# A change to a kernel

A Trainium2 kernel in Tile. Each change is traced through the code before it is run; then its result is given, and at the end why.

## The inputs

From the reference program:

~~~python
D_MODEL = 1024
BATCH = 1
SEQ = 512
DEPTH = 2
HEAD_DIM = 64
N_HEADS_A = 12
N_KV_A = 4
IDX_HEADS = 8
IDX_DIM = 64
IDX_ROPE_DIM = 32
TOPK_MAX = 256
DIL_PATTERNS = ((128, 1), (512, 4), (2048, 16))
HEADS_PER_DIL = 4
N_MEM_HEADS = 4
MEM_TOKENS = 256
D_FF = ((8 * D_MODEL // 3 + 255) // 256) * 256
BLK = 128
ROPE_THETA = 10000.0
EPS = 1e-6
NEG = -1e30
A_SIZES = (N_HEADS_A * HEAD_DIM, N_KV_A * HEAD_DIM, N_KV_A * HEAD_DIM,
           IDX_HEADS * IDX_DIM, IDX_DIM, IDX_HEADS, N_MEM_HEADS * HEAD_DIM)
A_IN = sum(A_SIZES)
A_OUT = (N_HEADS_A + N_MEM_HEADS) * HEAD_DIM
B_SIZES = (HEADS_PER_DIL * HEAD_DIM,) * (3 * len(DIL_PATTERNS)) + (N_MEM_HEADS * HEAD_DIM,)
B_IN = sum(B_SIZES)
B_OUT = (HEADS_PER_DIL + N_MEM_HEADS) * HEAD_DIM
kernel_name = 'hybrid_dsa_dilated_decoder'
_drawn_inputs = setup_inputs
def setup_inputs(seed: int = 0) -> dict:
    key = jax.random.key(seed)
    ks = jax.random.split(key, 24)
    f32 = jnp.float32
    def dense(k, fi, fo):
        return jax.random.normal(k, (fi, fo), f32) * fi ** -0.5
    def gain(k):
        return 1.0 + 0.02 * jax.random.normal(k, (D_MODEL,), f32)
    x = jax.random.normal(ks[0], (BATCH, SEQ, D_MODEL), f32)
    mem = jax.random.normal(ks[1], (BATCH, MEM_TOKENS, D_MODEL), f32)
    offs = jax.random.randint(ks[2], (BATCH, 1), 0, 1024, dtype=jnp.int32)
    positions = (jnp.arange(SEQ, dtype=jnp.int32)[None, :] + offs).astype(jnp.int32)
    return {
        'x': x, 'mem': mem, 'positions': positions,
        'l0_norm_mix': gain(ks[3]), 'l0_norm_mem': gain(ks[4]),
        'l0_w_in': dense(ks[5], D_MODEL, A_IN),
        'l0_w_mem_kv': dense(ks[6], D_MODEL, 2 * N_MEM_HEADS * HEAD_DIM),
        'l0_w_out': dense(ks[7], A_OUT, D_MODEL),
        'l0_norm_ffn': gain(ks[8]),
        'l0_w_gate_up': dense(ks[9], D_MODEL, 2 * D_FF),
        'l0_w_down': dense(ks[10], D_FF, D_MODEL),
        'l1_norm_mix': gain(ks[11]), 'l1_norm_mem': gain(ks[12]),
        'l1_w_in': dense(ks[13], D_MODEL, B_IN),
        'l1_w_mem_kv': dense(ks[14], D_MODEL, 2 * N_MEM_HEADS * HEAD_DIM),
        'l1_w_out': dense(ks[15], B_OUT, D_MODEL),
        'l1_norm_ffn': gain(ks[16]),
        'l1_w_gate_up': dense(ks[17], D_MODEL, 2 * D_FF),
        'l1_w_down': dense(ks[18], D_FF, D_MODEL),
        'final_norm': gain(ks[19]),
    }
def setup_inputs(seed=0):
    import zlib
    import numpy as np
    out = dict(_drawn_inputs(seed))
    spreads = {}
    factors = {'l0_norm_mix': 2.796,
     'l0_norm_mem': 8.0,
     'l0_norm_ffn': 3.72,
     'l1_norm_mix': 8.0,
     'l1_norm_mem': 8.0,
     'l1_norm_ffn': 12.265,
     'final_norm': 8.024}
    for name, (base, spread) in spreads.items():
        noise = np.random.default_rng([zlib.crc32(name.encode()), seed]).standard_normal(out[name].shape)
        drawn = base * np.exp(spread * noise) if base else spread * noise
        out[name] = __import__('jax').numpy.asarray(drawn.astype(out[name].dtype))
    for name, factor in factors.items():
        out[name] = (out[name] * factor).astype(out[name].dtype)
    return out
~~~

## The kernel

This version passes the check below. Parts that the changes do not touch are left out, as marked.

~~~python
import itertools
import math
import concourse.bass as bass
import concourse.tile as tile
import numpy as np
from concourse import mybir
F32 = mybir.dt.float32
F32R = mybir.dt.float32r
BF16 = mybir.dt.bfloat16
I32 = mybir.dt.int32
AF = mybir.ActivationFunctionType
ALU = mybir.AluOpType
AX = mybir.AxisListType
D = 1024
KT = D // 128
S = 512
NT = S // 128
MEM = 256
DFF = 2816
FT = DFF // 128
HD = 64
EPS = 1e-6
NEG = -1e30
GONE = -3e38
THETA = 10000.0
PAIRS0 = [(0, 3), (1, 4), (2, 5), (6, 9), (7, 10), (8, 11)]
IDX_ORDER = list(range(0, 16)) + list(range(32, 48)) + list(range(16, 32)) + list(range(48, 64))
DOWN_K = [(0, 8), (8, 16), (16, 22)]
def _cut(x, bits):
    q = 2.0 ** (bits - math.frexp(x)[1])
    return math.floor(x * q) / q
TWO_PI_1 = _cut(2 * math.pi, 10)
TWO_PI_2 = _cut(2 * math.pi - TWO_PI_1, 10)
TWO_PI_3 = 2 * math.pi - TWO_PI_1 - TWO_PI_2
def _split2(nc, hi, lo, src, lo_engine):
    nc.scalar.copy(hi, src)
    lo_engine.tensor_tensor(out=lo, in0=src, in1=hi.bitcast(F32), op=ALU.subtract)
def _weave(a, b, na=1, nb=1):
    live = True
    while live:
        live = False
        for g, n in ((a, na), (b, nb)):
            for _ in range(n):
                if next(g, g) is not g:
                    live = True
class _Trunk:
    def __init__(self, tc, io, pools):
        self.tc, self.nc, self.io = tc, tc.nc, io
        self.cst, self.act, self.wp, self.ps, self.dram = pools
        self.nps = 0
    def slot(self, name, dt=F32R):
        return self.act.tile([128, 512], dt, tag="s", bufs=20, name=name)
    def big(self, name, dt=F32R):
        return self.act.tile([128, 2048], dt, tag="big", bufs=10, name=name)
    TEMPS = {"raw": 6, "t": 2, "o": 2}
    def tmp(self, tag, dt=F32):
        return self.act.tile([128, 512], dt, tag=tag, bufs=self.TEMPS[tag], name=tag)
    def col(self, tag, n, bufs=4):
        return self.act.tile([128, n], F32, tag=tag, bufs=bufs, name=tag)
    BANKS = {"acc": 2, "S": 3, "T": 2, "O": 1}
    def psum(self, tag):
        return self.ps.tile([128, 512], F32, tag=tag, bufs=self.BANKS[tag], name="ps" + tag)
    RING = ["acc", "S", "T", "S", "acc", "T", "S", "O"]
    def psum_any(self):
        self.nps += 1
        return self.psum(self.RING[self.nps % 8])
    def constants(self):
        nc, c = self.nc, self.cst
        self.ones = c.tile([128, 128], F32, name="ones")
        nc.vector.memset(self.ones, 1.0)
        self.ident = c.tile([128, 128], F32, name="ident")
        nc.gpsimd.affine_select(out=self.ident, in_=self.ones, pattern=[[-1, 128]], compare_op=ALU.is_equal,
                                fill=0.0, base=0, channel_multiplier=1)
        self.half_pi = c.tile([128, 1], F32, name="half_pi")
        nc.vector.memset(self.half_pi, math.pi / 2)
    def masks(self):
        nc, c = self.nc, self.cst
        zero = self.tmp("t")
        nc.vector.memset(zero[:, :128], 0.0)
        u = self.tmp("o")
        nc.gpsimd.affine_select(out=u[:, :128], in_=zero[:, :128], pattern=[[1, 128]], compare_op=ALU.is_ge,
                                fill=NEG, base=0, channel_multiplier=-1)
        nc.gpsimd.affine_select(out=u[:, 128:256], in_=zero[:, :128], pattern=[[-1, 128]], compare_op=ALU.is_ge,
                                fill=NEG, base=0, channel_multiplier=1)
        self.window = c.tile([128, 2, 128], BF16, name="window")
        nc.vector.tensor_copy(self.window.rearrange("p a b -> p (a b)"), u[:, :256])
        self.causal = self.window[:, 1]
        di = self.tmp("t", I32)
        nc.gpsimd.iota(di[:, :128], pattern=[[-1, 128]], base=128, channel_multiplier=1)
        nc.vector.tensor_scalar(di[:, :128], di[:, :128], 3, None, op0=ALU.bitwise_and)
        nc.vector.tensor_copy(u[:, 256:384], di[:, :128])
        nc.vector.tensor_scalar(u[:, 256:384], u[:, 256:384], 0.0, NEG, op0=ALU.is_gt, op1=ALU.mult)
        self.strided = c.tile([128, 2, 128], BF16, name="strided")
        nc.vector.tensor_copy(self.strided[:, 0], u[:, 128:256])
        nc.vector.tensor_tensor(out=self.strided[:, 1], in0=u[:, 256:384], in1=u[:, 128:256], op=ALU.add)
    def angles(self):
        nc = self.nc
        pos, ang = self.pos, self.tmp("raw")
        n = 256
        nc.vector.tensor_copy(pos[:, 128:256], pos[:, :128].bitcast(I32))
        for j in range(2):
            nc.vector.tensor_scalar(ang[:, j * 128:(j + 1) * 128], pos[:, 128:256], self.freq[:, j:j + 1], None,
                                    op0=ALU.mult)
        a, k, ki = ang[:, :n], ang[:, n:], pos[:, n:].bitcast(I32)
        nc.vector.tensor_scalar(k, a, 1 / (2 * math.pi), None, op0=ALU.mult)
        nc.vector.tensor_copy(ki, k)
        nc.vector.tensor_copy(k, ki)
        for part in (TWO_PI_1, TWO_PI_2, TWO_PI_3):
            nc.vector.scalar_tensor_tensor(a, k, -part, a, op0=ALU.mult, op1=ALU.add)
        nc.vector.tensor_scalar(a, a, -math.pi, math.pi, op0=ALU.max, op1=ALU.min)
        b, c = self.tmp("raw"), self.tmp("raw")
        nc.scalar.activation(b[:, n:], a, AF.Sin)
        nc.scalar.activation(c[:, n:], a, AF.Abs)
        nc.scalar.activation(c[:, :n], c[:, n:], AF.Sin, scale=-1.0, bias=self.half_pi)
        nc.vector.tensor_scalar(b[:, :n], b[:, n:], -1.0, None, op0=ALU.mult)
        self.saved = self.dram.tile([2, 3, 32, S], F32, name="saved")
        for j in (1, 0):
            for s, v in enumerate((b[:, :n], b[:, n:], c[:, :n])):
                nc.sync.dma_start(self.saved[j, s].rearrange("f (b t) -> b f t", b=4), v[:, j * 128:(j + 1) * 128])
    def angle_table(self, j, sine, t=None):
        t = self.tmp("raw") if t is None else t
        src = self.saved[j, 0 if sine else 2]
        n = 64 if sine else 32
        self.nc.sync.dma_start(t, bass.AP(tensor=src.tensor, offset=src.offset, ap=[[0, 128 // n], [S, n], [1, S]]))
        return t
    def load(self, src, shape):
        wf = self.wp.tile([128, 2112], F32, tag="wf", bufs=2, name="wf")
        n = 1
        for s in shape:
            n *= s
        v = wf[:, :n]
        if len(shape) == 2:
            v = v.rearrange("p (a b) -> p a b", a=shape[0])
        self.nc.sync.dma_start(v, src)
        return v
    def wsplit(self, w, lo_engine):
        n = w.shape[-1]
        wh = self.wp.tile([128, 1056], F32R, tag="wh", bufs=3, name="wh")[:, :n]
        wl = self.wp.tile([128, 1056], F32R, tag="wl", bufs=3, name="wl")[:, :n]
        _split2(self.nc, wh, wl, w, lo_engine)
        return wh, wl
    def chunks(self, name, order, lo=("gpsimd", "vector")):
        src = self.io[name]
        for a in range(0, len(order), 2):
            m = min(2, len(order) - a)
            w = self.load(src[order[a]:order[a] + m].rearrange("t p n -> p t n"), [m, KT * 128])
            for j in range(m):
                yield self.wsplit(w[:, j], getattr(self.nc, lo[j]))
    def mm3(self, out, wh, wl, xh, xl, first=True, last=True):
        mm = self.nc.tensor.matmul
        n = len(wh)
        for k in range(n):
            mm(out, wh[k], xh[k], start=first and k == 0, stop=False)
            mm(out, wh[k], xl[k], start=False, stop=False)
            mm(out, wl[k], xh[k], start=False, stop=last and k == n - 1)
    def proj(self, out, w, xh, xl):
        self.projs([(out, w)], xh, xl)
    def proj_steps(self, out, w, xh, xl):
        mm = self.nc.tensor.matmul
        wh, wl = w
        for k in range(KT):
            s = slice(k * 128, (k + 1) * 128)
            mm(out, wh[:, s], xh[k], start=k == 0, stop=False)
            mm(out, wh[:, s], xl[k], start=False, stop=False)
            mm(out, wl[:, s], xh[k], start=False, stop=k == KT - 1)
            if k % 2:
                yield 1
    def projs(self, jobs, xh, xl):
        mm = self.nc.tensor.matmul
        for k in range(KT):
            s = slice(k * 128, (k + 1) * 128)
            for out, (wh, wl) in jobs:
                mm(out, wh[:, s], xh[k], start=k == 0, stop=False)
                mm(out, wh[:, s], xl[k], start=False, stop=False)
                mm(out, wl[:, s], xh[k], start=False, stop=k == KT - 1)
    def rsqrt_cols(self, ssq, n, keep=False):
        nc = self.nc
        v = self.col("rs_v", 4)[:, :n]
        nc.vector.tensor_scalar(v, ssq, 1.0 / D, EPS, op0=ALU.mult, op1=ALU.add)
        yi = self.act.tile([128, 4], I32, tag="rs_i", bufs=2, name="rs_i")[:, :n]
        y = (self.cst.tile([128, n], F32, name="rs_keep") if keep else self.col("rs_y", 4))[:, :n]
# ... lines 182 to 189 left out
    def ssq_cols(self, parts, n=NT, by_residue=False, keep=False):
        nc = self.nc
        p = self.psum("acc")
        a = parts[0]
        if len(parts) > 1:
            with self.tc.high_priority():
                nc.vector.tensor_tensor(out=a, in0=a, in1=parts.pop(), op=ALU.add)
        for i in range(n):
            b = a.rearrange("p (n r) -> p r n", r=4)[:, i] if by_residue else a[:, i * 128:(i + 1) * 128]
            nc.tensor.matmul(p[:, i * 2:i * 2 + 2], b, self.ones[:, :2], start=True, stop=True)
        with self.tc.high_priority():
            return self.rsqrt_cols(p[:, :2 * n].rearrange("p (i t) -> p i t", t=2)[:, :, 0], n, keep)
    def row(self, cols, n, dst=None):
        nc = self.nc
        dg = self.tmp("raw")
        with self.tc.high_priority():
            for i in range(n):
                nc.vector.tensor_scalar(dg[:, i * 128:(i + 1) * 128], self.ident, cols[:, i:i + 1], None, op0=ALU.mult)
        p = self.psum("acc")
        nc.tensor.matmul(p[:, :n * 128], self.ones, dg[:, :n * 128], start=True, stop=True)
        if dst is None:
            dst = self.act.tile([128, 512], F32, tag="R", bufs=1, name="R")
        nc.scalar.copy(dst[:, :n * 128], p[:, :n * 128])
        return dst
    def squares(self, n=S):
        nc = self.nc
        parts = []
        def square(out, x, by):
            if by:
                by.tensor_tensor(out=out, in0=x, in1=x, op=ALU.mult)
            else:
                nc.scalar.activation(out, x, AF.Square)
        def add(x, part, engine, by=None):
            if part == len(parts):
                parts.append(self.act.tile([128, 512], F32, tag=("ssq", "o")[part], bufs=(1, self.TEMPS["o"])[part],
                                           name="ssq")[:, :n])
                square(parts[part], x, by)
                return
            sq = self.tmp("t")[:, :n]
            square(sq, x, by)
            engine.tensor_tensor(out=parts[part], in0=parts[part], in1=sq, op=ALU.add)
        return add, parts
    def prep(self, gi, early=7, squares=()):
        nc = self.nc
        xh, xl = [], []
        add, parts = self.squares()
        for k in range(KT):
            g = self.gains[:, gi, k:k + 1]
            if k % 4 == 0:
                bh, bl = self.big("xh"), self.big("xl")
            b = slice((k % 4) * S, (k % 4 + 1) * S)
            h, l = bh[:, b], bl[:, b]
            nc.scalar.activation(h, self.xT[:, k], AF.Copy, scale=g)
            nc.vector.scalar_tensor_tensor(l, self.xT[:, k], g, h.bitcast(F32), op0=ALU.mult, op1=ALU.subtract)
            add(self.xT[:, k], int(k >= early), nc.gpsimd if k < early else nc.vector,
                nc.gpsimd if k in squares else None)
            xh.append(h)
            xl.append(l)
        return xh, xl, parts
    def rope_proj(self, w, xh, xl, cs, sn, hi, lo, any_bank=False, by_residue=False):
        p = self.psum_any() if any_bank else self.psum("acc")
        self.proj(p, w, xh, xl)
        return self.rope(p, cs, sn, hi, lo, by_residue)
    def rope(self, p, cs, sn, hi, lo, by_residue=False, mul=None, add=None, split=None, twice=None):
        nc = self.nc
        raw, sw = self.tmp("raw"), self.tmp("raw")
        if twice is not None:
            for a in (0, 64):
                nc.scalar.copy(raw[a:a + 64], p[:64])
        else:
            nc.scalar.copy(raw, p)
        for a, b in ((0, 32), (32, 0), (64, 96), (96, 64)):
            b %= 128 if twice is None else 64
            nc.scalar.copy(sw[a:a + 32], p[b:b + 32])
        mul = mul or nc.gpsimd
        mul.tensor_tensor(out=raw, in0=raw, in1=cs, op=ALU.mult)
        mul.tensor_tensor(out=sw, in0=sw, in1=sn, op=ALU.mult)
        (add or nc.vector).tensor_tensor(out=raw, in0=raw, in1=sw, op=ALU.add)
        if twice is not None:
            nc.vector.tensor_tensor(out=raw, in0=raw, in1=twice, op=ALU.mult)
        if by_residue:
            _split2(nc, hi.rearrange("p (r n) -> p r n", r=4), lo.rearrange("p (r n) -> p r n", r=4),
                    raw.rearrange("p (n r) -> p r n", r=4), nc.vector)
        else:
            _split2(nc, hi, lo, raw, split or nc.vector)
        return hi, lo
    def plain_proj(self, w, xh, xl, row, scale, name, n=S, hi=None, lo=None, any_bank=False):
        p = self.psum_any() if any_bank else self.psum("acc")
        self.proj(p[:, :n], w, xh, xl)
        return self.plain(p, row, scale, name, n, hi, lo)
    def plain(self, p, row, scale, name, n=S, hi=None, lo=None, engine=None):
        nc = self.nc
        t = self.tmp("t")[:, :n]
        if engine:
            nc.scalar.activation(t, p[:, :n], AF.Copy, scale=scale)
            engine.tensor_tensor(out=t, in0=t, in1=row[:, :n], op=ALU.mult)
        else:
            nc.vector.scalar_tensor_tensor(t, p[:, :n], scale, row[:, :n], op0=ALU.mult, op1=ALU.mult)
        hi = self.slot(name + "h")[:, :n] if hi is None else hi
        lo = self.slot(name + "l")[:, :n] if lo is None else lo
        _split2(nc, hi, lo, t, engine or nc.vector)
        return hi, lo
    def tables(self, R, j, mul=None):
        out = []
        for sine in (False, True):
            t = self.slot("table", F32)
            src = self.angle_table(j, sine)
            (mul or self.nc.gpsimd).tensor_tensor(out=t, in0=src, in1=R, op=ALU.mult)
            out.append(t)
        return out
    def values(self, p, col, dst, nh):
        nc = self.nc
        pv = p.rearrange("p (h d) -> p h d", h=nh)
        for s in range(2):
            src = pv[:, s::2]
            hi = dst[:, s::2, s * 64:s * 64 + 64]
            lo = dst[:, s::2, 64 - s * 64:128 - s * 64]
            nc.scalar.activation(hi, src, AF.Copy, scale=col)
            nc.vector.scalar_tensor_tensor(lo, src, col, hi.bitcast(F32), op0=ALU.mult, op1=ALU.subtract)
    def token_weights(self, src, n):
        w = self.load(src, [KT * n])
        wh, wl = [], []
        for c in range(2):
            h, l = self.wsplit(w[:, c * 4 * n:(c + 1) * 4 * n], (self.nc.vector, self.nc.gpsimd)[c])
            wh += [h[:, k * n:(k + 1) * n] for k in range(4)]
            wl += [l[:, k * n:(k + 1) * n] for k in range(4)]
        return wh, wl
    def token_major(self, out, w, ks, xh, xl, i, by_residue=False):
        wh, wl = w
        mm = self.nc.tensor.matmul
        b = slice(i, None, 4) if by_residue else slice(i * 128, (i + 1) * 128)
        for k in ks:
            mm(out, xh[k][:, b], wh[k], start=k == 0, stop=False)
            mm(out, xl[k][:, b], wh[k], start=False, stop=False)
            mm(out, xh[k][:, b], wl[k], start=False, stop=k == KT - 1)
    def scores(self, units):
        mm = self.nc.tensor.matmul
        for a in range(3):
            for out, qh, ql, kh, kl, rows, qs, ks in units:
                mm(out, (ql if a == 1 else qh)[rows, qs], (kl if a == 2 else kh)[rows, ks], start=a == 0, stop=a == 2)
    def transposes(self, t, n):
        pt = self.psum("T")
        for j, c in enumerate(range(n) if isinstance(n, int) else n):
            self.nc.tensor.transpose(pt[:, j * 128:(j + 1) * 128], t[:, c * 128:(c + 1) * 128], self.ident)
        return pt
    def pv_out(self, po, s, o):
        nc = self.nc
        a = slice(s * 64, s * 64 + 64)
        b = slice(64 - s * 64, 128 - s * 64)
        t = self.tmp("t")
        nc.scalar.copy(t[a], po[b])
        nc.vector.tensor_tensor(out=o[a], in0=po[a], in1=t[a], op=ALU.add)
    def spread(self, f):
        b = self.tmp("raw")
        self.nc.gpsimd.tensor_copy(b.rearrange("p (i s d) -> p i s d", i=4, s=2),
                                   f[:, :, :, None].to_broadcast([128, 4, 2, 64]))
        return b
    def rows(self, b, row=None):
        nc = self.nc
        p = self.transposes(b, 4)
        if row is None:
            row = self.act.tile([128, 512], F32, tag="R", bufs=1, name="frow")
        nc.scalar.copy(row, p)
        return row
    def finish_pair(self, o, b, engine=None):
        nc = self.nc
        engine = engine or nc.vector
        engine.tensor_tensor(out=o, in0=o, in1=self.rows(b), op=ALU.mult)
        hi, lo = self.slot("oh"), self.slot("ol")
        _split2(nc, hi, lo, o, engine)
        return hi, lo
    def inverse(self, den):
        self.nc.vector.reciprocal(den, den)
        return self.spread(den)
    def memory_load(self):
        src = self.io["mem"].rearrange("(k p) n -> p k n", p=128)
        mem = []
        for a in range(0, KT, 2):
            t = self.slot("mem", F32).rearrange("p (k n) -> p k n", k=2)
            self.nc.sync.dma_start(t, src[:, a:a + 2])
            mem += [t[:, 0], t[:, 1]]
        return mem
    def memory_squares(self, mem):
        add, parts = self.squares(MEM)
        for m in mem:
            add(m, 0, self.nc.gpsimd, self.nc.gpsimd)
        return parts
    def memory_split(self, l, mem):
        nc = self.nc
        gi = 1 if l == 0 else 4
        mh, ml = self.big("mh"), self.big("ml")
        for k in range(KT):
            g = self.gains[:, gi, k:k + 1]
            b = slice(k * MEM, (k + 1) * MEM)
            nc.scalar.activation(mh[:, b], mem[k], AF.Copy, scale=g)
            nc.vector.scalar_tensor_tensor(ml[:, b], mem[k], g, mh[:, b].bitcast(F32),
                                           op0=ALU.mult, op1=ALU.subtract)
        return mh, ml
    def memory_kv(self, l, m):
# ... lines 389 to 395 left out
        for j in range(2):
            p = self.psum("acc")
            self.proj(p[:, :MEM], w[j], xh, xl)
            ps.append(p)
            if j == 0:
                yield
        for j in range(2):
            t = self.slot("km")
            km.append(self.plain(ps[j], self.mem_row, 1.0, "km", n=MEM, hi=t[:, :MEM], lo=t[:, MEM:]))
        yield
        w = self.token_weights(self.io[f"mv{l}"], 256)
        for i in range(2):
            p = self.psum("acc")[:, :256]
            self.token_major(p, w, range(KT), xh, xl, i)
            t = self.slot("vm")
            self.values(p, self.mem_cols[:, i:i + 1], t.rearrange("p (h d) -> p h d", h=4), 4)
            vm.append(t)
            yield
        self.mem_kv = km, vm
    def memory_attention(self, qm, early):
# ... lines 416 to 419 left out
        def score(pr, ip):
            (qh, ql), (kh, kl) = qm[pr], km[pr]
            if ip == 0:
                st[pr] = [self.big("pth"), self.big("ptl")], self.col("den", 8, bufs=6).rearrange(
                    "p (i s) -> p i s", i=4)
            den = st[pr][1]
# ... lines 426 to 430 left out
            for s in range(2):
                p = ps[s]
                nm = self.col("nm", 2)
                nc.vector.tensor_reduce(nm, p.rearrange("p (s n) -> p s n", s=2), axis=AX.X, op=ALU.max, negate=True)
                t = self.tmp("raw")
                for i in range(2):
                    b = slice(i * MEM, (i + 1) * MEM)
# ... lines 438 to 440 left out
        def turn(pr, ip):
            vh, vl = (t.rearrange("p (c q) -> p c q", c=4) for t in st[pr][0])
            for s in range(2):
                pt = self.transposes(st[pr, ip, s], [0, 2, 1, 3])
                q = slice(ip * 256, (ip + 1) * 256)
                c = slice(2 * s, 2 * s + 2)
                _split2(nc, vh[:, c, q], vl[:, c, q], pt.rearrange("p (c q) -> p c q", c=2), nc.vector)
        def pv(pr, s):
            vh, vl = (t.rearrange("p (c q) -> p c q", c=4) for t in st[pr][0])
            if s == 0:
                st[pr, "o"] = self.tmp("o") if early else self.slot("o", F32)
            po = self.psum("O")
            h = 2 * pr + s
            for c in range(2):
                v = vm[c][:, h * 128:(h + 1) * 128]
                mm(po, v, vh[:, 2 * s + c], start=c == 0, stop=False)
                mm(po, v, vl[:, 2 * s + c], start=False, stop=c == 1)
            self.pv_out(po, s, st[pr, "o"])
        def invert(pr):
            st[pr, "b"] = self.inverse(st[pr][1])
        def finish(pr):
            o = st[pr, "o"]
            self.mem_out.append(self.finish_pair(o, st[pr, "b"], nc.gpsimd) if early else (o, st[pr][1]))
        for f, *a in ((score, 0, 0), (score, 0, 1), (turn, 0, 0), (turn, 0, 1), (score, 1, 0), (pv, 0, 0),
                      (score, 1, 1), (turn, 1, 0), (pv, 0, 1), (turn, 1, 1), (finish, 0), (pv, 1, 0), (pv, 1, 1), (finish, 1)):
# ... lines 466 to 469 left out
    def exp_scores(self, p, bias, t, nm, den):
        nc = self.nc
        nc.vector.tensor_tensor_reduce(t, p, bias, scale=-0.125, scalar=3e38, op0=ALU.add, op1=ALU.min, accum_out=nm)
        nc.scalar.activation(t, t, AF.Exp, bias=nm, scale=-1.0, accum_out=den)
    def out_proj(self, name, outs):
# ... lines 475 to 479 left out
        for a in range(0, KT, per):
            w = self.load(src[a:a + per].rearrange("t p n -> p t n"), [per, nk * 128])
            for b in range(0, per, step):
                ww = w[:, b:b + step].rearrange("p t n -> p (t n)")
                wh, wl = self.wsplit(ww, nc.gpsimd)
                for c in range(step):
                    p = self.psum("acc")
                    sl = [slice((c * nk + k) * 128, (c * nk + k + 1) * 128) for k in range(nk)]
                    for k in range(0, nk, 2):
                        self.mm3(p, [wh[:, s] for s in sl[k:k + 2]], [wl[:, s] for s in sl[k:k + 2]],
                                 [o[0] for o in outs[k:k + 2]], [o[1] for o in outs[k:k + 2]],
                                 first=k == 0, last=k + 2 == nk)
# ... lines 492 to 495 left out
    def add_x(self, t, p):
        self.nc.vector.tensor_tensor(out=self.xT[:, t], in0=self.xT[:, t], in1=p, op=ALU.add)
    def ffn(self, l):
# ... lines 499 to 503 left out
        for f in range(FT):
            w = self.load(src[f], [2, 1024])
            ps = []
            for j in range(2):
                p = self.psum_any()
                self.proj(p, self.wsplit(w[:, j], nc.gpsimd if j else nc.vector), xh, xl)
                ps.append(p)
                if f == 0:
                    if j == 0:
                        cols = self.ssq_cols(parts)
                    else:
                        R = self.row(cols, NT)
            g = self.tmp("raw")
            u = self.tmp("raw")
            m = self.tmp("o")
            nc.vector.tensor_tensor(out=g, in0=ps[0], in1=R, op=ALU.mult)
# ... lines 520 to 529 left out
            _split2(nc, h, lo, m, nc.vector)
            mh.append(h)
            ml.append(lo)
        src = self.io[f"dn{l}"]
        for t in range(KT):
            p = self.psum_any()
            for a, b, m in ((0, 16, 2), (16, 22, 1)):
                w = self.load(src[t][:, a * 128:b * 128], [(b - a) * 128])
                for c in range(m):
                    k0 = a + c * 8
                    k1 = min(k0 + 8, b)
                    wh, wl = self.wsplit(w[:, (k0 - a) * 128:(k1 - a) * 128], nc.gpsimd if c else nc.vector)
                    sl = [slice(k * 128, (k + 1) * 128) for k in range(k1 - k0)]
                    self.mm3(p, [wh[:, s] for s in sl], [wl[:, s] for s in sl], mh[k0:k1], ml[k0:k1],
                             first=k0 == 0, last=k1 == FT)
            self.add_x(t, p)
    def topk(self, score):
        nc = self.nc
        for r in range(16):
            for i in (3, 2, 1):
                n = (i + 1) * 128
                m8 = self.col("m8", 8, bufs=6)
                nc.vector.max(m8, score[i][:, :n])
                nc.vector.match_replace(score[i][:, :n], m8, score[i][:, :n], GONE)
            yield
        for i in (1, 2, 3):
            n = (i + 1) * 128
            nc.vector.tensor_scalar(score[i][:, :n], score[i][:, :n], 0.9 * GONE, NEG, op0=ALU.is_gt, op1=ALU.mult)
    def layer0(self):
# ... lines 559 to 564 left out
        ws = itertools.chain(self.chunks("in0", [2, 3]), self.chunks("in0", [4, 5]),
                             self.chunks("in0", list(range(6, 15)), lo=("gpsimd", "gpsimd")))
        def product(tag="T"):
            p = self.psum(tag)
            self.proj(p, next(ws), xh, xl)
            return p
# ... lines 571 to 574 left out
        R = self.row(cols, NT)
        qih, qil = self.big("qih"), self.big("qil")
        def index_q(j, p):
            b = slice(j * 512, (j + 1) * 512)
            self.rope(p, ci, si, qih[:, b], qil[:, b], mul=(nc.vector, nc.gpsimd)[j > 1])
        wiT = self.tmp("o")
        nc.scalar.activation(wiT[64:72], pk[64:72], AF.Copy, scale=8 ** -0.5 * 64 ** -0.5)
        kih, kil = self.rope(pk, ci, si, self.slot("kih"), self.slot("kil"), mul=nc.vector, twice=R)
        index_q(0, pq)
        p2 = product()
        index_q(1, p1)
        mem_parts = self.memory_squares(mem)
        wi = self.col("wi", 8 * NT, bufs=1).rearrange("p (i h) -> p i h", i=NT)
        pt = self.psum("S")
        for i in range(NT):
            nc.tensor.transpose(pt[:, i * 8:(i + 1) * 8], wiT[64:72, i * 128:(i + 1) * 128], self.ident[64:72, 64:72])
        for i in range(NT):
            nc.vector.tensor_scalar(wi[:, i], pt[:, i * 8:(i + 1) * 8], cols[:, i:i + 1], cols[:, i:i + 1],
                                    op0=ALU.mult, op1=ALU.mult)
        score = [None] + [self.slot("score", F32) for _ in range(3)]
        def logits(j):
            for i in (1, 2, 3):
                n = (i + 1) * 128
                sc = score[i]
                q = slice(j * 512 + i * 128, j * 512 + (i + 1) * 128)
                ps = [self.psum("S") for _ in range(2)]
                self.scores([(ps[s][:, :n], qih, qil, kih, kil, slice(s * 64, s * 64 + 64), q, slice(0, n))
                             for s in range(2)])
                for s in range(2):
                    t = self.tmp(("t", "o")[s])
                    w = wi[:, i, 2 * j + s:2 * j + s + 1]
                    self.mark = nc.scalar.activation(t[:, :n], ps[s][:, :n], AF.Relu)
                    if j + s == 0:
                        nc.vector.tensor_scalar(sc[:, :n], t[:, :n], w, None, op0=ALU.mult)
                    else:
                        nc.vector.scalar_tensor_tensor(sc[:, :n], t[:, :n], w, sc[:, :n], op0=ALU.mult, op1=ALU.add)
                if j == 3:
                    nc.gpsimd.affine_select(out=sc[:, i * 128:n], in_=sc[:, i * 128:n], pattern=[[-1, 128]],
                                            compare_op=ALU.is_ge, fill=NEG, base=0, channel_multiplier=1)
                yield 1
        kb = self.big("k").rearrange("p (c n) -> p c n", c=4)
        K, Q, qm = [], [], []
        def index_steps(j):
            p = self.psum("T")
            yield from self.proj_steps(p, next(ws), xh, xl)
            index_q(j, p)
        def rope_steps(dst, *out, tag="acc"):
            p = self.psum(tag)
            yield from self.proj_steps(p, next(ws), xh, xl)
            dst.append(self.rope(p, cs, sn, *out, add=nc.gpsimd, split=nc.gpsimd))
        V = self.big("v").rearrange("p (i n) -> p i n", i=NT)
        def value_steps():
            w = self.token_weights(self.io["vw0"], 256)
            for i in range(NT):
                p = self.psum("T")
                for k in range(0, KT, 4):
                    self.token_major(p[:, :256], w, range(k, k + 4), xh, xl, i)
                    yield
                self.values(p[:, :256], cols[:, i:i + 1], V[:, i].rearrange("p (h d) -> p h d", h=4), 4)
        p3 = product()
        index_q(2, p2)
        cs, sn = self.tables(R, 0)
        index_q(3, p3)
        steps = itertools.chain(rope_steps(K, kb[:, 0], kb[:, 1], tag="O"), value_steps())
        next(steps)
        self.mem_cols = self.ssq_cols(mem_parts, n=2, keep=True)
        every = itertools.chain.from_iterable(logits(j) for j in range(4))
        _weave(itertools.islice(steps, 12), every, nb=1)
        self.mem_row = self.row(self.mem_cols, 2, dst=self.cst.tile([128, MEM], F32, name="mem_row"))
        mem = self.memory_split(0, mem)
        for _ in steps:
            pass
        for _ in rope_steps(K, kb[:, 2], kb[:, 3], tag="T"):
            pass
        for c in range(2):
            p = self.psum("acc")
            self.proj(p, next(ws), xh, xl)
            qm.append(self.plain(p, R, 0.125, "qm", engine=nc.gpsimd))
        for _ in self.memory_kv(0, mem):
            pass
        self.masks()
        mema = self.memory_attention(qm, True)
        next(mema)
        def queries(n):
            for c in range(n):
                yield from rope_steps(Q, self.slot("qh"), self.slot("ql"))
        _weave(queries(3), mema, nb=1, na=1)
        for _ in self.topk(score):
            pass
        st = {}
        outs = []
        units = [(pr, blocks) for pr in range(6) for blocks in ((0, 1), (2,), (3,))]
        def score_unit(u):
            pr, blocks = units[u]
            qh, ql = Q[pr]
            kh, kl = K[pr // 3]
            if u % 3 == 0:
                st[pr] = (self.col("den", 8, bufs=6).rearrange("p (i s) -> p i s", i=4),
                          [[self.big("pt").rearrange("p (c q) -> p c q", c=4) for _ in range(2)] for _ in range(2)])
            ps = [self.psum("S") for _ in range(2)]
            st["t", u] = [self.tmp("raw") for _ in range(2)]
            a = 0
            for i in blocks:
                n = (i + 1) * 128
                self.scores([(ps[s][:, a:a + n], qh, ql, kh, kl, slice(s * 64, s * 64 + 64), slice(i * 128, n),
                              slice(0, n)) for s in range(2)])
                bias = self.causal if i == 0 else score[i][:, :n]
                for s in range(2):
                    self.exp_scores(ps[s][:, a:a + n], bias, st["t", u][s][:, a:a + n], self.col("nx", 2, bufs=6)[:, :1],
                                    st[pr][0][:, i, s:s + 1])
                a += n
        def turn_unit(u):
            pr, blocks = units[u]
            n = sum(i + 1 for i in blocks)
            for s in range(2):
                vh, vl = st[pr][1][s]
                pt = self.transposes(st["t", u][s], n)
                if len(blocks) == 2:
                    parts = [(0, slice(0, 256), pt[:, :256]), (1, slice(128, 256), pt[:, 256:384])]
                else:
                    i = blocks[0]
                    parts = [(slice(0, n), slice(i * 128, n * 128), pt[:, :n * 128].rearrange("p (c q) -> p c q", q=128))]
                for c, q, src in parts:
                    nc.scalar.copy(vh[:, c, q], src)
                for c, q, src in parts:
                    nc.vector.tensor_tensor(out=vl[:, c, q], in0=src, in1=vh[:, c, q].bitcast(F32), op=ALU.subtract)
        def pv_unit(pr, s):
            if s == 0:
                st[pr, "o"] = self.tmp("o")
            vh, vl = st[pr][1][s]
            po = self.psum("O")
            kv = PAIRS0[pr][s] // 3
            for j in range(NT):
                v = V[:, j, kv * 128:(kv + 1) * 128]
                b = slice(j * 128, S)
                mm(po[:, b], v, vh[:, j, b], start=j == 0, stop=False)
                mm(po[:, b], v, vl[:, j, b], start=False, stop=j == NT - 1)
            self.pv_out(po, s, st[pr, "o"])
        ahead = 2
        spread = {}
        nu = len(units)
        outs = list(self.mem_out)
        fill = queries(3)
        for u in range(-ahead, nu + 4):
            if 0 <= u < nu:
                turn_unit(u)
            if u + ahead < nu:
                score_unit(u + ahead)
            pr = u // 3 - 1
            if u >= 3 and pr < 6:
                if u % 3 == 0:
                    spread[pr] = self.inverse(st[pr][0])
                if u % 3 < 2:
                    pv_unit(pr, u % 3)
                else:
                    outs.append(self.finish_pair(st[pr, "o"], spread[pr], nc.gpsimd if pr < 5 else nc.vector))
                    if pr == 1:
                        fill = itertools.chain(fill, self.out_proj("out0a", outs[:4]))
                    if pr == 3:
                        fill = itertools.chain(fill, self.out_proj("out0b", outs[4:6]))
            for _ in range(1 + (u % 3 > 0)):
                next(fill, None)
        for _ in itertools.chain(fill, self.out_proj("out0c", outs[6:])):
            pass
    def token_maps(self):
        nc = self.nc
        self.to = self.slot("to", F32).rearrange("p (r n) -> p r n", r=4)
        for r in range(4):
            for i in range(4):
                b = slice(32 * i, 32 * i + 32)
                nc.gpsimd.affine_select(out=self.to[:, r, b], in_=self.ones[:, b], pattern=[[-4, 32]],
                                        compare_op=ALU.is_equal, fill=0.0, base=-r, channel_multiplier=1)
    def merge(self, st0, st12):
        nc, mm = self.nc, self.nc.tensor.matmul
        p = self.psum("acc")
        for r in range(4):
            mm(p[:, r * 16:(r + 1) * 16], self.to[:, r],
               st0.rearrange("p i x -> p (i x)"), start=True, stop=True)
        y = self.col("my", 16, bufs=2).rearrange("p (r x) -> p r x", r=4)
        pv = p[:, :64].rearrange("p (r i x) -> p r i x", r=4, i=4)
        for i in range(4):
            b = slice(32 * i, 32 * i + 32)
            nc.vector.tensor_copy(y[b], pv[b, :, i])
        m = self.col("mm", 8, bufs=2).rearrange("p (r s) -> p r s", r=4)
        nc.vector.tensor_tensor(out=m, in0=y[:, :, :2], in1=st12[:, :, :2], op=ALU.min)
        e = self.col("me", 16, bufs=2).rearrange("p (g r s) -> p g r s", g=2, r=4)
        nc.vector.tensor_tensor(out=e[:, 0], in0=m, in1=y[:, :, :2], op=ALU.subtract)
        nc.vector.tensor_tensor(out=e[:, 1], in0=m, in1=st12[:, :, :2], op=ALU.subtract)
        nc.scalar.activation(e, e, AF.Exp)
        d = self.col("md", 16, bufs=2).rearrange("p (g r s) -> p g r s", g=2, r=4)
        nc.vector.tensor_tensor(out=d[:, 0], in0=e[:, 0], in1=y[:, :, 2:], op=ALU.mult)
        nc.vector.tensor_tensor(out=d[:, 1], in0=e[:, 1], in1=st12[:, :, 2:], op=ALU.mult)
        nc.vector.tensor_tensor(out=m, in0=d[:, 0], in1=d[:, 1], op=ALU.add)
        nc.vector.reciprocal(m, m)
        f = self.col("mf", 16, bufs=2).rearrange("p (g r s) -> p g r s", g=2, r=4)
        for g in range(2):
            nc.vector.tensor_tensor(out=f[:, g], in0=e[:, g], in1=m, op=ALU.mult)
        return f[:, 0], f[:, 1]
    def layer1(self):
# ... lines 774 to 777 left out
        for j in range(2):
            p = self.psum_any()
            self.proj(p, next(ws), xh, xl)
            pq.append(p)
            if j == 0:
                cols = self.ssq_cols(parts)
            else:
                R = self.row(cols, NT)
                self.cols4 = self.ssq_cols(parts, by_residue=True)
        cs, sn = self.tables(R, 0)
        qm = [self.plain(p, R, 0.125, "qm") for p in pq]
        mem = self.load(self.io["mem"].rearrange("(k p) n -> p k n", p=128), [KT, MEM])
        mem = self.memory_split(1, [mem[:, k] for k in range(KT)])
        P = [None] * 4
        st0 = [self.col("st0", 16, bufs=2).rearrange("p (i x) -> p i x", i=4) for _ in range(2)]
        st12 = [self.col("st12", 16, bufs=2).rearrange("p (i x) -> p i x", i=4) for _ in range(2)]
        V = {}
        qk0, QK = [[], []], [[[], []], [[], []]]
        done = set()
        def until(what):
            while what not in done:
                yield
        def qk(g, dst):
            p = self.psum("acc")
            yield from self.proj_steps(p, next(ws), xh, xl)
            dst.append(self.rope(p, cs, sn, self.slot("qkh"), self.slot("qkl"), by_residue=g > 0))
        def g0_scores(pr, i):
            (qh, ql), (kh, kl) = qk0[pr]
# ... lines 806 to 817 left out
        def g12_scores(pr, r, QK):
            q = slice(r * 128, (r + 1) * 128)
            ps = [self.psum("S") for _ in range(2)]
            for g in range(2):
                (qh, ql), (kh, kl) = QK[g]
                self.scores([(ps[s][:, g * 128:(g + 1) * 128], qh, ql, kh, kl, slice(s * 64, s * 64 + 64), q, q)
                             for s in range(2)])
            for s in range(2):
                self.exp_scores(ps[s][:, :256], self.strided.rearrange("p a b -> p (a b)"),
                                P[2 * pr + s][:, 1024 + r * 256:1024 + (r + 1) * 256],
                                st12[pr][:, r, s:s + 1], st12[pr][:, r, 2 + s:3 + s])
        def values(g):
            w = self.token_weights(self.io["v1"][g], 256)
            for r in range(4):
                p = self.psum("acc")[:, :256]
                for k in range(0, KT, 4):
                    self.token_major(p, w, range(k, k + 4), xh, xl, r, by_residue=g > 0)
# ... lines 835 to 841 left out
        T = {}
        def turn(h, start, n, a):
            if a == 0:
                T[h, start] = self.big("pt")
            t = T[h, start]
            m = min(4, n - a)
            b = slice(a * 128, (a + m) * 128)
            pt = self.transposes(P[h][:, start + a * 128:], m)
            _split2(nc, t[:, b], t[:, 1024 + a * 128:1024 + (a + m) * 128], pt[:, :m * 128], nc.vector)
        def head_v(g, c, h):
            return V[g, c][:, h * 128:(h + 1) * 128]
        O, O12, F, outs = [None] * 2, [None] * 2, [None] * 2, []
        def g0_pv(h):
            t = T[h, 0]
            if h % 2 == 0:
                O[h // 2] = self.slot("o", F32)
            po = self.psum("O")
            for c in (0, 2, 1, 3):
                b = slice(c * 128, min(c + 2, 4) * 128)
                n = b.stop - b.start
                for lo in range(2):
                    x = t[:, 1024 * lo + 2 * c * 128:1024 * lo + 2 * c * 128 + n]
                    mm(po[:, b], head_v(0, c, h), x, start=c + lo == 0, stop=c == 3 and lo == 1)
            self.pv_out(po, h % 2, O[h // 2])
        def g12_pv(h):
            t = T[h, 1024]
            if h % 2 == 0:
                O12[h // 2] = self.slot("o12", F32)
            po = self.psum("O")
            for r in range(4):
                for g in range(2):
                    for lo in range(2):
                        x = t[:, 1024 * lo + (2 * r + g) * 128:1024 * lo + (2 * r + g + 1) * 128]
                        mm(po[:, r * 128:(r + 1) * 128], head_v(g + 1, r, h), x, start=r + g + lo == 0,
                           stop=r == 3 and g + lo == 2)
            self.pv_out(po, h % 2, O12[h // 2])
        def factor(pr):
            F[pr] = [self.spread(f) for f in self.merge(st0[pr], st12[pr])]
        def scale(pr):
            w = self.slot("w", F32)
            nc.vector.tensor_tensor(out=w.rearrange("p (r n) -> p r n", r=4),
                                    in0=O[pr].rearrange("p (n r) -> p r n", r=4),
                                    in1=self.rows(F[pr][0]).rearrange("p (r n) -> p r n", r=4), op=ALU.mult)
            F[pr] = w, self.rows(F[pr][1], self.slot("f12", F32))
        def join(pr):
            w, row = F[pr]
            u = O12[pr]
            nc.vector.tensor_tensor(out=u, in0=u, in1=row, op=ALU.mult)
            nc.vector.tensor_tensor(out=w, in0=w, in1=u, op=ALU.add)
            hi, lo = self.slot("oh"), self.slot("ol")
            _split2(nc, *(a.rearrange("p (n r) -> p r n", r=4) for a in (hi, lo)),
                    w.rearrange("p (r n) -> p r n", r=4), nc.vector)
            outs.append((hi, lo))
        def products():
            yield from qk(0, qk0[0])
# ... lines 897 to 963 left out
                if h % 2:
                    join(h // 2)
                yield
        for _ in self.memory_kv(1, mem):
            pass
        _weave(products(), attention())
        for _ in self.out_proj("out1b", outs):
            pass
    def final(self):
        nc = self.nc
        add, parts = self.squares()
        for k in range(KT):
            add(self.xT[:, k], int(k == 7), nc.gpsimd)
        R = self.row(self.ssq_cols(parts), NT)
        for k in range(KT):
            o = self.slot("y", F32)
            nc.vector.scalar_tensor_tensor(o, self.xT[:, k], self.gains[:, 6, k:k + 1], R, op0=ALU.mult, op1=ALU.mult)
            nc.sync.dma_start(self.io["out"][k * 128:(k + 1) * 128, :], o)
    def run(self):
        nc = self.nc
        self.xT = self.cst.tile([128, KT, S], F32, name="xT")
        self.gains = self.cst.tile([128, 7, KT], F32, name="gains")
        nc.sync.dma_start(self.gains, self.io["gains"])
        self.freq = self.cst.tile([128, 2], F32, name="freq")
        nc.sync.dma_start(self.freq, self.io["freq"])
        self.pos = self.tmp("raw")
        src = self.io["pos"]
        nc.sync.dma_start(self.pos[:, :128].bitcast(I32),
                          bass.AP(tensor=src.tensor, offset=src.offset, ap=[[128, 4], [0, 32], [1, 128]]))
        w = self.wp.tile([128, 2112], F32, tag="wf", bufs=2, name="wf")
        self.first = [w[:, :1024], w[:, 1024:2048]]
        for k in range(KT):
            nc.sync.dma_start(self.xT[:, k], self.io["x"][k * 128:(k + 1) * 128, :])
            if k < 2:
                nc.sync.dma_start(self.first[k], self.io["in0"][k])
        self.constants()
        self.layer0()
        self.ffn(0)
        self.layer1()
        self.ffn(1)
        self.final()
def body(tc, io):
    with tc.tile_pool(name="cst", bufs=1) as cst, tc.tile_pool(name="act", bufs=1) as act, \
            tc.tile_pool(name="wp", bufs=1) as wp, \
            tc.tile_pool(name="ps", bufs=1, space=bass.MemoryType.PSUM) as ps, \
            tc.tile_pool(name="dram", bufs=1, space=bass.MemoryType.DRAM) as dram, \
            tc.manual_schedule(engines={mybir.EngineType.PE}):
        _Trunk(tc, io, (cst, act, wp, ps, dram)).run()
def _cols(start, heads, order=None):
    order = list(range(HD)) if order is None else order
    return [start + h * HD + d for h in heads for d in order]
def _tiled(w, tiles):
    k = w.shape[0] // 128
    a = w[:, np.concatenate(tiles)].reshape(k, 128, len(tiles), 128)
    return np.ascontiguousarray(a.transpose(2, 1, 0, 3)).reshape(len(tiles), 128, k * 128)
def _rows(w, cols):
    k = w.shape[0] // 128
    a = w[:, cols].reshape(k, 128, len(cols))
    return np.ascontiguousarray(a.transpose(1, 0, 2)).reshape(128, k * len(cols))
# ... lines 1023 to 1035 left out
    tiles = [_cols(1792, (0,), IDX_ORDER) + list(range(1856, 1864)) + _cols(1864, (0,))[:56]]
# ... lines 1037 to 1047 left out
    tiles = [_cols(2304, (0, 1)), _cols(2304, (2, 3))]
# ... lines 1049 to 1067 left out
def kernel(**inputs):
    import concourse.bacc as bacc
    from concourse.bass_utils import run_bass_kernel_spmd
    nc = bacc.Bacc("TRN2", target_bir_lowering=False, num_devices=1)
    arrays = pack(inputs)
    io = {k: nc.dram_tensor("in_" + k, v.shape, mybir.dt.from_np(v.dtype), kind="ExternalInput").ap()
          for k, v in arrays.items()}
    io["out"] = nc.dram_tensor("out_x", (D, S), F32, kind="ExternalOutput").ap()
    with tile.TileContext(nc, schedule_with_timeline_sim=True) as tc:
        body(tc, io)
    r = run_bass_kernel_spmd(nc, [{"in_" + k: v for k, v in arrays.items()}], core_ids=[0])
    return np.ascontiguousarray(r.results[0]["out_x"].T)[None]
~~~

## The check

Each version is built for the chip and then run in the instruction-level simulator with its race detector on. The run must end, and the outputs must be finite and agree with the reference within bounds. A version can fail by a data race, a semaphore race, a deadlock, NaN or inf, wrong values, a read of memory that it has not written, or a refusal by the build. The simulator fills memory that was never written with NaN and refuses most reads of bytes that still belong to an earlier tile. Tile gives a tile its slot at its first write; tiles of one tag take their slots in the order in which the code first writes them, while other ready work may be reordered; a deadlock over slots is found when the kernel is built.

## Change 1, to the kernel above

~~~diff
--- before.py
+++ after.py
@@ -49,10 +49,10 @@
         self.cst, self.act, self.wp, self.ps, self.dram = pools
         self.nps = 0
     def slot(self, name, dt=F32R):
-        return self.act.tile([128, 512], dt, tag="s", bufs=20, name=name)
+        return self.act.tile([128, 512], dt, tag="s", bufs=19, name=name)
     def big(self, name, dt=F32R):
         return self.act.tile([128, 2048], dt, tag="big", bufs=10, name=name)
-    TEMPS = {"raw": 6, "t": 2, "o": 2}
+    TEMPS = {"raw": 8, "t": 2, "o": 2}
     def tmp(self, tag, dt=F32):
         return self.act.tile([128, 512], dt, tag=tag, bufs=self.TEMPS[tag], name=tag)
     def col(self, tag, n, bufs=4):
@@ -124,7 +124,7 @@
         self.nc.sync.dma_start(t, bass.AP(tensor=src.tensor, offset=src.offset, ap=[[0, 128 // n], [S, n], [1, S]]))
         return t
     def load(self, src, shape):
-        wf = self.wp.tile([128, 2112], F32, tag="wf", bufs=2, name="wf")
+        wf = self.wp.tile([128, 2048], F32, tag="wf", bufs=2, name="wf")
         n = 1
         for s in shape:
             n *= s
@@ -135,8 +135,8 @@
         return v
     def wsplit(self, w, lo_engine):
         n = w.shape[-1]
-        wh = self.wp.tile([128, 1056], F32R, tag="wh", bufs=3, name="wh")[:, :n]
-        wl = self.wp.tile([128, 1056], F32R, tag="wl", bufs=3, name="wl")[:, :n]
+        wh = self.wp.tile([128, 1024], F32R, tag="wh", bufs=3, name="wh")[:, :n]
+        wl = self.wp.tile([128, 1024], F32R, tag="wl", bufs=3, name="wl")[:, :n]
         _split2(self.nc, wh, wl, w, lo_engine)
         return wh, wl
     def chunks(self, name, order, lo=("gpsimd", "vector")):
@@ -990,7 +990,7 @@
         src = self.io["pos"]
         nc.sync.dma_start(self.pos[:, :128].bitcast(I32),
                           bass.AP(tensor=src.tensor, offset=src.offset, ap=[[128, 4], [0, 32], [1, 128]]))
-        w = self.wp.tile([128, 2112], F32, tag="wf", bufs=2, name="wf")
+        w = self.wp.tile([128, 2048], F32, tag="wf", bufs=2, name="wf")
         self.first = [w[:, :1024], w[:, 1024:2048]]
         for k in range(KT):
             nc.sync.dma_start(self.xT[:, k], self.io["x"][k * 128:(k + 1) * 128, :])
~~~

### Trace

1. The hunks in order.
 - `slot`: tag "s" goes from 20 to 19 buffers of 2048 B.
 - `TEMPS`: "raw" goes from 6 to 8 buffers of 2048 B.
 - `load`: the "wf" width goes from 2112 to 2048.
 - `wsplit`: "wh" and "wl" go from 1056 to 1024.
 - `run`: the first "wf" tile goes from 2112 to 2048.
 - No PSUM tag, engine or operand changes.

2. Does any weight view exceed the smaller tiles? `chunks` loads at most 2*1024 = 2048. `token_weights` with n=256 loads 8*256 = 2048 and splits 4*256 = 1024. `ffn` loads `[2, 1024]`. The down part loads 16*128 = 2048 and splits at most 8*128 = 1024. Layer 1's memory load is 8*256 = 2048. `self.first` ends at column 2048. In `out_proj`, `per` and `step` are set on lines left out; groups of 4 and 2 give tiles of whole 128 columns, and 2112 is not a multiple of 128. The printed users all fit.

3. Space in bytes per partition.
 - Change: -2048 (s), +4096 (raw), -512 (wf), -768 (wh and wl), net +768.
 - New act total: s 38912, big 81920, raw 16384, t 4096, o 4096, R 2048, ssq 2048 = 149504.
 - wp: wf 16384, wh 12288, wl 12288 = 40960.
 - cst: xT 16384, ones and ident 1024, window and strided 1024, mem_row 1024, gains 224, small columns about 96 = 19776.
 - Small act columns, taken at 32-byte granularity, come to about 1984.
 - The sum is about 212224 against about 212,800 (the Trainium skill's SBUF page gives about 208 KiB usable).
 It fits by several hundred bytes, provided the omitted lines add no large tag.

4. Can two more "raw" buffers hurt? They only delay reuse of a slot. Each tile is still written before it is read, for example `sw` and `raw` in `rope`. Closed.

5. Does layer 0 hold more than 19 "s" tiles? During the memory attention: score 3, cs and sn 2, qm 4, km 2, vm 2 = 13, and the first query pair makes 15. In the main loop `fill` makes 2+2+1 calls for u=-2..0, so the query ropes land at u=0, 2 and 5. At u=5: score 3, cs/sn 2, memory outputs 4, pair 0's output 2, query pairs 2, 3 and 4 = 6, giving 17. The last query pair makes 19, and `rope` has already read cs and sn before `_split2` writes hi, so they can be released. At u=8, 11 and 14 the count is at most 17. Layer 0 fits.

6. Does the FFN fit? `mh.append(h)` and `ml.append(lo)` run for each of FT = 22 tiles, so 44 halves of [128,512] exist. `for t in range(KT)` then reads `mh[k0:k1]` up to 22, so none is released before the down projection starts. Meanwhile `prep` holds two "xh" and two "xl" big tiles, read by `self.proj(...)` through f=21. The big tag has 10, which leaves 6 big tiles of four halves: 24. The other 20 halves need tag "s". With 20 buffers the demand 24+20 = 44 is met exactly; with 19 the capacity is 43.

7. Could the missing half live elsewhere? The lines that choose `h` and `lo` are left out. "raw" and "o" rotate in each trip for g, u and m, "t" serves the squares in `prep`, and R is read in every trip. The xh/xl big tiles become free only after the projections of f=21, so only the last pair could move into one, if the omitted code took big tiles last and left slots spare. The exact match of 44 with 24+20 speaks against that.

8. What follows if the 20th slot is requested? Its first write waits for the release of an earlier "s" tile. All 19 hold gate-up results whose last reader is the last down projection. That matmul accumulates over all 22 halves, including the one not yet written. PE order is fixed by `manual_schedule`, and no order of the other engines releases a slot. The wait closes into a cycle, found at the build.

9. Layer 1 briefly: cs/sn, qm, km, vm, the qk pairs, outputs and very likely the values share tag "s", but `values`, `products` and `attention` are partly left out, so its peak cannot be formed.

10. Weighing: widths, space and layer 0 close. The first likely failure is slot exhaustion on tag "s" in the first FFN, independent of schedule. The remaining doubt is the hidden placement of h and lo. The forecast is a deadlock over slots at the build.

Verdict before the run: it deadlocks (chance of passing: 24 in 100).

### Result

The version deadlocked.

~~~text
DeadlockException: Deadlock detected!
Tile ml_4540 (needed by I-4542, InstTensorTensor from kernel.py::37) is waiting for a slot of tag 's' of pool 'act' (bufs=19); all of that tag's slots are held by mh_3900, mh_3971, mh_4042, mh_4113, mh_4184, mh_4255, mh_4326, mh_4397, mh_4468, mh_4539, ml_3901, ml_3972, ml_4043, ml_4114, ml_4185, ml_4256, ml_4327, ml_4398, ml_4469.
Tile wh_4688 (needed by I-4690, InstTensorCopy from kernel.py::36) is waiting for a slot of tag 'wh' (without tag= or offset=, a tile's tag is its name) of pool 'wp' (bufs=3); all of that tag's slots are held by wh_4604, wh_4630, wh_4658.
Tile wf_4770 (needed by I-4771, InstDMACopy from kernel.py::134) is waiting for a slot of tag 'wf' (without tag= or offset=, a tile's tag is its name) of pool 'wp' (bufs=2); all of that tag's slots are held by wf_4686, wf_4712.
If the tiles on a line above must be live at the same time, raise bufs= for their tag or give some of them another tag.
  line 1076, in kernel: with tile.TileContext(nc, schedule_with_timeline_sim=True) as tc:
~~~

## Trying a fix

Step 6 found it: ten `mh` and nine `ml` tiles fill tag `s` at bufs=19, and `ml_4540`, the partner of `mh_4539`, is the missing twentieth. The `wh` and `wf` lines follow. The repair returns buffer 20 and pays its 2048 bytes from `raw`, keeping seven.

~~~diff
--- before.py
+++ after.py
@@ -50,8 +50,8 @@
         self.nps = 0
     def slot(self, name, dt=F32R):
-        return self.act.tile([128, 512], dt, tag="s", bufs=19, name=name)
+        return self.act.tile([128, 512], dt, tag="s", bufs=20, name=name)
     def big(self, name, dt=F32R):
         return self.act.tile([128, 2048], dt, tag="big", bufs=10, name=name)
-    TEMPS = {"raw": 8, "t": 2, "o": 2}
+    TEMPS = {"raw": 7, "t": 2, "o": 2}
     def tmp(self, tag, dt=F32):
         return self.act.tile([128, 512], dt, tag=tag, bufs=self.TEMPS[tag], name=tag)
~~~

Twenty `s` slots cover the demand of the FFN, as in the passing kernel, and seven `raw` buffers still exceed its six. The total stays at about 212224 bytes against about 212,800, since one 2048-byte buffer moves between tags. The main risk is a small tag on a left-out line that uses up the several hundred spare bytes. The narrower weight tiles fit every printed user. A pass is likely. Chance of passing: 88 in 100.

The patched version passed the check.

The check passes, so twenty `s`, seven `raw` and the narrower weight tiles fit in space and order. The patch cures the fault: the missing half gets a slot of its own. It takes back the cut of tag `s` and gives up one of the two added `raw` buffers. Placing that half in another tag might mend it too if a slot there stays free long enough, but the lines that choose the tag are left out and this was not run. The narrower tiles passed only together with the rest, and the patched version was not run on a chip.

## Why change 1 failed

The rule comes from the code and the message: a tile keeps its slot until its last access, read or write, and a wait for a slot closes into a cycle when all of that tag's slots are held and none of the holders' last accesses can finish before the waiting tile is written. Here the last accesses are the reads by the down matmuls, which accumulate over all 44 halves. Before the change, the twentieth `s` buffer protected these lines, with no slot to spare.

On a chip. The build stops while the instructions are being ordered, so no program exists and nothing reaches a chip.

The trace in hindsight. The forecast was right. Steps 6 and 8 decided it: the demand of 24 + 20 against 19 slots, then a release that waits for the missing half. Step 8 miscounts when it says that the accumulation covers "all 22 halves": it covers 22 pairs, so 44 halves, as step 6 has it. The cycle is the same.

Steps 6 and 7 rested on the left-out lines that choose `h` and `lo`. The message settles that a twentieth half did ask for tag "s"; that the other 24 sit in big tiles stays likely. The pass of the patched version, which has the same total as step 3, settles that the space suffices. It also bears out the fit in step 2, the weight views of `out_proj` included. The peak of layer 1 with 19 slots, left open in step 9, stays untested, since the patched version has 20.

To carry over. When a change lowers `bufs=` of a tag, count for each phase the tiles that must live together until their last access, such as the 44 halves that the down projection reads, and compare that with the slots that the tags holding them have left beside their other live tiles.
